# Two-layer adaLN transformer trunk: latent and forgetting attention, dense then routed experts

A Trainium2 kernel in Tile, and a series of changes to it. Each change is traced through the code, then its result is given.

The kernel streams packed weight units from DRAM through a ring of `raw` tiles, and `Stream.pump` works through their pieces in the order of `early_order` and `moe_order`. Matrix pieces are split into F32R high and low halves and multiplied on TensorE, by `mm3` or by the loops of `wide` and `down` in `experts`, into PSUM banks of tags A, B and C, while the `ada` pieces are folded on VectorE with silu of `c` into the modulation columns `mod` or, through a matmul with `ones`, into gate rows. Layer 0 runs `mixer` and `dense`; layer 1 runs `mixer` and `experts`, with a guarded `overflow` path for experts that receive more than 128 rows. The residual stays in `x_sb`, and each `close` adds a gated block output to it and transposes the normalised rows for the next block. The framework allocates the slots and places every semaphore from the tracked accesses to each tile.

## The inputs

The reference program's inputs, by name, type and shape:

~~~text
x: float32 [1, 256, 1024]
c: float32 [1, 1024]
positions: int32 [1, 256]
ada_w: float32 [2, 1024, 6144]
ada_b: float32 [2, 6144]
attn_norm_g: float32 [2, 1024]
w_in: float32 [2, 1024, 1960]
q_norm_g: float32 [2, 256]
w_uq: float32 [2, 256, 768]
kv_norm_g: float32 [2, 128]
w_ukv: float32 [2, 128, 1024]
fox_forget_b: float32 [2, 8]
mla_out_g: float32 [2, 512]
fox_out_g: float32 [2, 512]
w_o: float32 [2, 1024, 1024]
ffn_norm_g: float32 [2, 1024]
dense_w_gate: float32 [1, 1024, 3584]
dense_w_up: float32 [1, 1024, 3584]
dense_w_down: float32 [1, 3584, 1024]
router_w: float32 [1, 1024, 8]
moe_w_gate: float32 [1, 8, 1024, 3584]
moe_w_up: float32 [1, 8, 1024, 3584]
moe_w_down: float32 [1, 8, 3584, 1024]
final_norm_g: float32 [1024]
~~~

## The kernel

This version passes the check below. Parts that the changes do not touch are left out, as marked.

~~~python
import math
from collections import deque
from contextlib import ExitStack
from functools import partial
import numpy as np
import concourse.bass as bass
import concourse.tile as tile
from concourse import mybir
from concourse.bass import ds
from concourse._compat import with_exitstack
F32 = mybir.dt.float32
F32R = mybir.dt.float32r
BF16 = mybir.dt.bfloat16
I32 = mybir.dt.int32
U32 = mybir.dt.uint32
AF = mybir.ActivationFunctionType
ALU = mybir.AluOpType
AX = mybir.AxisListType
P = 128
D = 1024
KD = D // P
S = 256
NB = S // P
H = 8
HD = 64
ROPE = 32
FF = 3584
NF = FF // P
E = 8
CH = 4
FC = FF // CH
NFC = FC // P
DEPTH = 2
EPS = 1e-6
MLA_SCALE = 96.0 ** -0.5
FOX_SCALE = 0.125
NEG = -1.0e30
CAP = P
V_ADAB, V_ATTN, V_FFN, V_QN, V_KVN, V_OUT, V_FB = 0, 48, 56, 64, 66, 67, 75
V_LAYER = 76
C_ID, C_FREQ, C_PHASE, C_SIGN, C_TRI, C_ONES, C_MASK, C_IOTA = 0, 128, 129, 130, 132, 260, 388, 644
C_ALL = 772
RAW = 2048
RAW_BUFS = 8
SPLIT = 1024
GATES = (2, 5)
HELD = ((1, 5),)
SPLIT_BUFS = 4
MORE_BUFS = 5
LAST = 3
AHEAD = (1, 2)
TWO_PI = 2.0 * math.pi
ROUND = 12582912.0
PI_IN = 3.1415925
def _two_pi_parts():
    a = np.float32(6.28125)
    b = np.float32(np.floor((TWO_PI - float(a)) * 2.0 ** 21) / 2.0 ** 21)
    c = np.float32(TWO_PI - float(a) - float(b))
    return float(a), float(b), float(c)
class Stream:
    def __init__(self, nc, sources, pieces, raw_pool, split_pool, fold):
        self.nc, self.sources, self.pieces = nc, sources, pieces
        self.raw_pool, self.split_pool, self.fold = raw_pool, split_pool, fold
        self.left = [0] * len(sources)
        for u, *_ in pieces:
            self.left[u] += 1
        self.raw, self.pool_of, self.bufs = {}, {}, RAW_BUFS
        self.loaded = self.oldest = self.next_prep = 0
        self.prepped = self.given = self.released = 0
        self.ready, self.late, self.late_by = [], [], 6
        self.turns = [(split_pool, "whi", "wlo", SPLIT_BUFS)] * SPLIT_BUFS
        self.halves, self.held = [], {}
    def extend(self, raws, splits):
        for i in range(MORE_BUFS):
            self.pool_of[self.loaded + i] = raws
        self.bufs += MORE_BUFS
        self.turns.append(splits)
        self.load()
    def load(self, most=None):
        while self.oldest < len(self.sources) and not self.left[self.oldest]:
            self.raw.pop(self.oldest)
            self.oldest += 1
        while self.loaded < min(self.oldest + (most or self.bufs), len(self.sources)):
            src, n = self.sources[self.loaded]
            pool = self.pool_of.setdefault(self.loaded, self.pool_of.get(self.loaded - self.bufs,
                                                                          self.raw_pool))
            t = pool.tile([P, RAW], F32, tag="raw", name=f"raw{self.loaded}")
            self.nc.sync.dma_start(t[:, :n], src)
            self.raw[self.loaded] = t
            self.loaded += 1
    def prep(self, lazy=False):
# ... lines 92 to 103 left out
        else:
            self.turns.append(self.turns.pop(0))
            pool, *tags, bufs = self.turns[-1]
            hi, lo = (pool.tile([P, SPLIT], F32R, tag=tag, name=f"w{i}", bufs=bufs) for tag in tags)
            self.nc.scalar.activation(hi[:, :n], raw, AF.Copy)
            if not lazy:
                self.rest(len(self.ready))
# ... lines 111 to 113 left out
    def rest(self, n=None):
        n = len(self.ready) if n is None else n
        while len(self.ready) - len(self.halves) < n:
            u, raw, hi, lo = self.halves.pop(0)
            self.nc.vector.tensor_sub(lo, raw, hi.bitcast(F32))
            self.used(u)
    def used(self, u):
        self.left[u] -= 1
        self.load()
    def pump(self, most=None, need=0, lazy=False):
        n = 0
        while self.next_prep < len(self.pieces) and (most is None or n < most):
            if self.pieces[self.next_prep][3] is None:
                ahead = len(self.turns) - (self.prepped >= self.given + need)
                if self.prepped >= self.released + ahead:
                    break
            self.prep(lazy)
            n += 1
    def idle(self, most):
        self.released = self.given
        self.pump(most)
        self.settle()
    def settle(self, every=False):
        left = []
        for item in self.late:
            if every or item[1] <= 0:
                for put in item[0]() or ():
                    put()
            else:
                item[1] -= 1
                left.append(item)
        self.late = left
    def get(self, n=1):
        self.settle()
        self.released = self.given
        self.pump(need=n)
        self.rest(n)
        self.given += n
        got, self.ready = self.ready[:n], self.ready[n:]
        assert len(got) == n
        return got if n > 1 else got[0]
@with_exitstack
def trunk_kernel(ctx: ExitStack, tc: tile.TileContext, x, c, positions, w_early, w_moe, router_w,
                 vecs, ada_b, final_g, consts, out):
    nc = tc.nc
    keep = ctx.enter_context(tc.tile_pool(name="keep", bufs=1))
    raw_pool = ctx.enter_context(tc.tile_pool(name="raws", bufs=RAW_BUFS))
    split_pool = ctx.enter_context(tc.tile_pool(name="splits", bufs=SPLIT_BUFS))
    tiny = ctx.enter_context(tc.tile_pool(name="tiny", bufs=2))
    psum = ctx.enter_context(tc.tile_pool(name="psum", bufs=1, space=bass.MemoryType.PSUM))
    ctx.enter_context(tc.manual_schedule())
    def scratch(shape, dtype, name):
        return tiny.tile(shape, dtype, tag="w2", name=name, bufs=4)
    def bank(tag, shape, name):
        return psum.tile(shape, F32, tag=tag, name=name, bufs={"A": 4, "B": 2, "C": 2}[tag])
    c_sb = keep.tile([P, KD], F32, name="c_sb")
    cn = keep.tile([P, C_ALL], F32, name="cn")
    vc = keep.tile([P, DEPTH * V_LAYER], F32, name="vc")
    x_sb = keep.tile([P, NB, D], F32, name="x_sb")
    rw = keep.tile([P, KD * E + P - E], F32, name="rw")
    pos_i = keep.tile([P, S], I32, name="pos_i")
    mod = [keep.tile([P, 48], F32, name=f"mod{l}") for l in range(DEPTH)]
    rope_t = keep.tile([P, S], F32, name="rope_t")
    eps = keep.tile([P, 1], F32, name="eps")
    one = keep.tile([P, 1], F32, name="one")
    nc.sync.dma_start(c_sb, c)
    nc.sync.dma_start(pos_i[64:P], bass.AP(tensor=positions.tensor, offset=positions.offset,
                                           ap=[[0, 64], [1, S]]))
    nc.sync.dma_start(cn[:, :C_TRI], consts[:, :C_TRI])
    nc.gpsimd.memset(rw[:, KD * E:], 0.0)
    nc.vector.memset(eps, EPS)
    nc.vector.memset(one, 1.0)
    ident = cn[:, C_ID:C_ID + P]
    tri = cn[:, C_TRI:C_TRI + P]
    ones = cn[:, C_ONES:C_ONES + P]
    mask = cn[:, C_MASK:C_MASK + 2 * P]
    iota = cn[:, C_IOTA:C_IOTA + P]
    def vec(l, at, n):
        return vc[:, l * V_LAYER + at:l * V_LAYER + at + n]
    rows = {}
    def row(src, name, pool, at=0, n=D):
        t = pool.tile([P, n], F32, name=name)
        nc.gpsimd.dma_start(t, bass.AP(tensor=src.tensor, offset=src.offset + at, ap=[[0, P], [1, n]]))
        return t
    c_act = keep.tile([P, KD], F32, name="c_act")
    nc.scalar.activation(c_act, c_sb, AF.Silu)
    fold_bank = ["B"]
    accs = {}
    def fold(w, l, section, k):
        if section not in GATES:
            nc.vector.tensor_tensor_reduce(out=w, in0=w, in1=c_row, scale=1.0,
                                           scalar=vec(l, V_ADAB + section * KD + k, 1), op0=ALU.mult,
                                           op1=ALU.add, accum_out=mod[l][:, section * KD + k:section * KD + k + 1])
            return None
        if k == 0:
            accs[l, section] = acc_pool.tile([P, D], F32, name="acc")
            nc.vector.tensor_scalar(accs[l, section], w, c_act[:, k:k + 1], None, ALU.mult)
        else:
            acc = accs[l, section]
            nc.vector.scalar_tensor_tensor(acc, w, c_act[:, k:k + 1], acc, ALU.mult, ALU.add)
        if k < KD - 1:
            return None
        def done():
            def add(hf, ps):
                g = rows[l, section][:, hf * 512:hf * 512 + 512]
                nc.vector.tensor_add(g, g, ps)
            adds = []
            for hf in range(2):
                ps = bank(fold_bank[0], [P, 512], "ps_fold")
                nc.tensor.matmul(ps, ones, accs[l, section][:, hf * 512:hf * 512 + 512], start=True, stop=True)
                adds.append(partial(add, hf, ps))
            return adds
        return done
    sources, pieces = [], []
    def unit(src, parts):
        n = sum(size_of(y) for y in parts)
        sources.append((bass.AP(tensor=src[0].tensor, offset=src[0].offset + src[1], ap=[[n, P], [1, n]]), n))
        o = 0
        for y in parts:
            place[y] = (len(sources) - 1, o)
            o += size_of(y)
        return P * n
    place = {}
    order = early_order()
    at = 0
    for parts in early_units():
# ... lines 240 to 247 left out
    for y in moe_order():
        if y in at:
            unit(at[y][:2], at[y][2])
        order.append(y)
    for y in order:
        pieces.append((*place[y], size_of(y), y[1:] if y[0] == "ada" else None))
    ws = Stream(nc, sources, pieces, raw_pool, split_pool, fold)
    def mm3(out_, lh, ll, rh, rl, start, stop):
        nc.tensor.matmul(out_, lh, rh, start=start, stop=False)
        nc.tensor.matmul(out_, lh, rl, start=False, stop=False)
        nc.tensor.matmul(out_, ll, rh, start=False, stop=stop)
    def square_sum(src, dst):
        j = scratch([P, 512], BF16, "junk")
        nc.scalar.activation(j, src, AF.Square, accum_out=dst)
    def row_r(ss, n, name, between=None):
        r = tiny.tile([P, 1], F32, name="r_" + name, bufs=4)
        part = eps
        for i in range(ss.shape[1] - 1):
            m = tiny.tile([P, 1], F32, name="rs_m", bufs=4)
            nc.vector.scalar_tensor_tensor(m, ss[:, i:i + 1], 1.0 / n, part, ALU.mult, ALU.add)
            part = m
        if between:
            between()
        nc.scalar.activation(r, ss[:, -1:], AF.Ln, scale=1.0 / n, bias=part)
        nc.scalar.activation(r, r, AF.Exp, scale=-0.5)
        return r
    def row_diag(ss, n, name, between=None):
        r = row_r(ss, n, name, between)
        dg = tiny.tile([P, P], F32, name="diag", bufs=4)
        nc.vector.tensor_scalar(dg, ident, r, None, ALU.mult)
        return r, dg
    def turned(src, b, dg, ps):
        for kk in range(len(ps)):
            for j in range(2):
                k = 2 * kk + j
                nc.tensor.matmul(ps[kk][:, j, b * P:(b + 1) * P], src[:, b, k * P:(k + 1) * P], dg,
                                 start=True, stop=True)
    def turned_x():
        ps = [bank(tag, [P, 2, S], "ps_nt") for tag in "BBCC"]
        for b in range(NB):
            ss = tiny.tile([P, 2], F32, name="ss", bufs=4)
            for hf in range(2):
                square_sum(x_sb[:, b, hf * 512:hf * 512 + 512], ss[:, hf:hf + 1])
            turned(x_sb, b, row_diag(ss, D, "x")[1], ps)
        return ps
    def scale_of(l, at_g, section, pool, name):
        a = pool.tile([P, KD], F32, name=name)
        nc.vector.scalar_tensor_tensor(a, mod[l][:, section * 8:section * 8 + 8], 1.0,
                                       vec(l, at_g, KD), ALU.add, ALU.mult)
        return a
    def split(hi, lo, src):
        nc.scalar.activation(hi, src, AF.Copy)
        nc.vector.tensor_sub(lo, src, hi.bitcast(F32))
    def modulated_T(l, at_g, sc, sh, ps, put, ready=None):
        ws.rest()
        n = len(ps)
        def made(kk, a, by_act):
            hf = scratch([P, 2, S], F32, "hf")
            for j in range(2):
                k = 2 * kk + j
                shift = mod[l][:, sh * KD + k:sh * KD + k + 1]
                if by_act:
                    nc.scalar.activation(hf[:, j], ps[kk][:, j], AF.Identity, scale=a[:, k:k + 1], bias=shift)
                else:
                    nc.vector.tensor_scalar(hf[:, j], ps[kk][:, j], a[:, k:k + 1], shift, ALU.mult, ALU.add)
            return hf
        if ready:
            a = tiny.tile([P, KD], F32, name="a_col")
            for kk in range(n):
                ready(kk)
                k = 2 * kk
                nc.vector.scalar_tensor_tensor(a[:, k:k + 2], mod[l][:, sc * KD + k:sc * KD + k + 2], 1.0,
                                               vec(l, at_g + k, 2), ALU.add, ALU.mult)
                put(kk, made(kk, a, True))
            return
        a = scale_of(l, at_g, sc, tiny, "a_col")
        hf = [made(kk, a, kk % 2) for kk in range(2)]
        for kk in range(n):
# ... lines 326 to 328 left out
    def split_T(hi, lo):
        return lambda kk, hf: split(hi[:, 2 * kk:2 * kk + 2], lo[:, 2 * kk:2 * kk + 2], hf)
    def close(l, section, acc, parts, n, table=None):
        ps = [bank(tag, [P, 2, S], "ps_nt") for tag in "BBCC"]
        ss = [tiny.tile([P, 2], F32, name="ss", bufs=4) for _ in range(NB)]
        rs = []
        for b in range(NB):
            for hf in range(2):
                for i in range(n):
                    parts(i, b, hf)
                c = slice(hf * 512, hf * 512 + 512)
                t = scratch([P, 512], F32, "gated")
                nc.vector.tensor_mul(t, acc[b][hf], rows[l, section][:, c])
                nc.vector.tensor_add(x_sb[:, b, c], x_sb[:, b, c], t)
                square_sum(x_sb[:, b, c], ss[b][:, hf:hf + 1])
            rs.append(row_diag(ss[b], D, "x", ws.rest if b else None))
        if table:
            nc.scalar.preload_act_table_set(table)
        turned(x_sb, 0, rs[0][1], ps)
        turned(x_sb, 1, rs[1][1], ps)
        return ps, [r for r, _ in rs]
    def rope_table():
        ang = scratch([P, S], F32, "ang")
        kf = scratch([P, S], F32, "kf")
        h = slice(64, P)
        nc.vector.tensor_copy(ang[h], pos_i[h])
        nc.vector.tensor_scalar(ang[h], ang[h], cn[h, C_FREQ:C_FREQ + 1], None, ALU.mult)
        nc.vector.tensor_scalar(kf[h], ang[h], 1.0 / TWO_PI, ROUND, ALU.mult, ALU.add)
        nc.vector.tensor_scalar(kf[h], kf[h], -ROUND, None, ALU.add)
        for part in _two_pi_parts():
            nc.vector.scalar_tensor_tensor(ang[h], kf[h], -part, ang[h], ALU.mult, ALU.add)
        nc.vector.tensor_scalar(ang[h], ang[h], cn[h, C_PHASE:C_PHASE + 1], None, ALU.add)
        nc.vector.tensor_scalar(kf[h], ang[h], math.pi, -TWO_PI, ALU.is_gt, ALU.mult)
        nc.vector.tensor_add(ang[h], ang[h], kf[h])
        nc.vector.tensor_scalar(ang[h], ang[h], -PI_IN, PI_IN, ALU.max, ALU.min)
        nc.scalar.activation(rope_t[h], ang[h], AF.Sin, scale=cn[h, C_SIGN:C_SIGN + 1])
    def column_products(hT_hi, hT_lo, ps):
        hi, lo = (x.rearrange("p (k m) -> p k m", k=KD) for x in ws.get())
        for k in range(KD):
            mm3(ps, hi[:, k], lo[:, k], hT_hi[:, k], hT_lo[:, k], k == 0, k == KD - 1)
    def mixer(l, pool, ps_x, loads=None, ready=None):
        hT_hi = pool.tile([P, KD, S], F32R, tag="hi8", name="hT_hi")
        hT_lo = pool.tile([P, KD, S], F32R, tag="lo8", name="hT_lo")
        modulated_T(l, V_ATTN, 1, 0, ps_x, split_T(hT_hi, hT_lo), ready)
        def project(ps):
            column_products(hT_hi, hT_lo, ps)
            after()
        aside = []
        def after():
            ws.idle(2)
            for steps in aside:
                next(steps, None)
# ... lines 381 to 384 left out
        sq = pool.tile([P, 3, S], F32, tag="sq", name="sq", bufs=1)
        fq = pool.tile([P, H, S], F32, tag="q", name="fq")
        fk = pool.tile([P, H, S], F32, tag="k", name="fk")
# ... lines 388 to 390 left out
        rot = pool.tile([P, S], F32, name="rot")
        cq_hi = pool.tile([P, 3, S], F32R, name="cq_hi")
        cq_lo = pool.tile([P, 3, S], F32R, name="cq_lo")
        def forget():
            def head_rows(name):
                return pool.tile([P, 3 * P], F32, tag="pr", name=name, bufs=3)[0:8, 0:S]
# ... lines 397 to 414 left out
        def norm_low_rank():
# ... lines 416 to 421 left out
            r = pool.tile([P, 2, S], F32, name="r_lr")
# ... lines 423 to 426 left out
            cf = pool.tile([P, 3, S], F32, tag="sq", name="cf", bufs=1)
# ... lines 428 to 446 left out
        sums = pool.tile([P, 2, NB, H], F32, name="sums")
        heads = [(1, h) for h in range(H)] + [(0, h) for h in range(H)]
        prob, probT, o_ps = {}, {}, {}
        def score(g, h):
# ... lines 451 to 454 left out
            sm = pool.tile([P, 3 * P], F32, name="sm", bufs=2)
            mx = tiny.tile([P, NB], F32, name="mx", bufs=3)
            pr = pool.tile([P, 3 * P], F32, tag="pr", name="pr", bufs=3)
# ... lines 458 to 464 left out
        v = [pool.tile([P, NB, 512], F32, name=f"v{g}") for g in range(2)]
# ... lines 466 to 481 left out
        def latent():
            nonlocal q, k
            ws.rest()
            q = pool.tile([P, H, S], F32, tag="q", name="q")
            k = pool.tile([P, H, S], F32, tag="k", name="k")
# ... lines 487 to 520 left out
        onT_hi = pool.tile([P, KD, S], F32R, tag="hi8", name="onT_hi")
        onT_lo = pool.tile([P, KD, S], F32R, tag="lo8", name="onT_lo")
        def turn(g, h):
            pr = prob.pop((g, h))
            ps = bank("B", [P, 3 * P], "ps_t")
            for i in range(3):
                nc.tensor.transpose(ps[:, i * P:(i + 1) * P], pr[:, i * P:(i + 1) * P], ident)
            pt = pool.tile([P, 3 * P], F32, name="pt", bufs=2)
            nc.scalar.activation(pt, ps, AF.Copy)
            probT[g, h] = pt
        def weigh(g, h):
            if h == 0:
                o_ps[g] = [bank("C", [P, 512], "ps_o") for _ in range(NB)]
            pt = probT.pop((g, h))
            d = slice(h * HD, min(h + 2, H) * HD)
            nc.tensor.matmul(o_ps[g][0][:, d], pt[:, 0:P], v[g][:, 0, d], start=True, stop=True)
            nc.tensor.matmul(o_ps[g][1][:, d], pt[:, P:2 * P], v[g][:, 0, d], start=True, stop=False)
            nc.tensor.matmul(o_ps[g][1][:, d], pt[:, 2 * P:], v[g][:, 1, d], start=False, stop=True)
        o_sb, o_dg = {}, {}
        def group_sums(g):
            rec = pool.tile([P, NB, H], F32, name="rec", bufs=2)
            nc.vector.reciprocal(rec, sums[:, g])
            o_sb[g] = pool.tile([P, NB, 512], F32, name="o_sb")
# ... lines 544 to 548 left out
            for b in range(NB):
                ss = tiny.tile([P, 1], F32, name="ss_o", bufs=4)
# ... lines 551 to 556 left out
            def high(kk, j):
                i = 4 * g + 2 * kk + j
                nc.scalar.activation(onT_hi[:, i], ps[kk][:, j], AF.Copy, scale=vec(l, V_OUT + i, 1))
            def low(kk, j):
                i = 4 * g + 2 * kk + j
                nc.vector.scalar_tensor_tensor(onT_lo[:, i], ps[kk][:, j], vec(l, V_OUT + i, 1),
                                               onT_hi[:, i].bitcast(F32), ALU.mult, ALU.subtract)
# ... lines 564 to 571 left out
        def out_part(kd, w, b, hf, start, stop):
            hi, lo = w
            t = slice(b * P, (b + 1) * P)
            c = slice(hf * 512, hf * 512 + 512)
            mm3(acc[b][hf], onT_hi[:, kd, t], onT_lo[:, kd, t], hi[:, c], lo[:, c], start, stop)
        def out_first(kd):
            if not acc:
                acc.extend([bank("A", [P, 512], "ps_w") for _ in range(2)] for _ in range(NB))
            w = ws.get()
            for b in range(NB):
                for hf in range(2):
                    out_part(kd, w, b, hf, kd == 4, False)
# ... lines 584 to 611 left out
    def dense(l, pool, ps_x):
        hT_hi = pool.tile([P, KD, S], F32R, name="dT_hi")
        hT_lo = pool.tile([P, KD, S], F32R, name="dT_lo")
# ... lines 615 to 618 left out
        def down(j, w, b, hf):
            t = slice(b * P, (b + 1) * P)
            c = slice(hf * 512, hf * 512 + 512)
            mm3(acc[b][hf], gs[j][0][:, t], gs[j][1][:, t], w[0][:, c], w[1][:, c], j == 0, j == NF - 1)
        for j in range(NF):
# ... lines 624 to 633 left out
            s = pool.tile([P, S], F32, name="silu", bufs=2)
            nc.scalar.activation(s, ps[:, 0], AF.Silu)
            nc.vector.tensor_mul(s, s, ps[:, 1])
            g_hi = pool.tile([P, S], F32R, name="dg_hi", bufs=LAST + 1)
            g_lo = pool.tile([P, S], F32R, name="dg_lo", bufs=LAST + 1)
# ... lines 639 to 646 left out
    def experts(l, outer, ps_x, rs):
        a = scale_of(l, V_FFN, 4, outer, "a_moe")
        xn = [outer.tile([P, NB, D], BF16, name=f"xn{i}") for i in range(3)]
        ident16 = outer.tile([P, P], BF16, name="ident16")
        tri16 = outer.tile([P, P], BF16, name="tri16")
        ones16 = outer.tile([P, P], BF16, name="ones16")
        for dst, src in ((ident16, ident), (tri16, tri), (ones16, ones)):
            nc.gpsimd.tensor_copy(dst, src)
        posm = outer.tile([P, NB, E], F32, name="posm")
        gates = outer.tile([P, NB, E], F32, name="gates")
        most = outer.tile([P, 1], I32, name="most")
        def shift_col(k):
            return mod[l][:, 24 + k:25 + k]
        back, xe = {}, {}
        def pick(e):
            pk = outer.tile([P, NB, CAP], BF16, name="pick")
# ... lines 663 to 669 left out
            bt = outer.tile([P, S], F32R if e + 1 < E else F32, tag="back", name="back", bufs=2)
# ... lines 671 to 673 left out
        with tc.tile_pool(name="route", bufs=1, reuse_waits="tile") as pool:
            hT = pool.tile([P, KD, S], F32, name="rT")
            rest = [pool.tile([P, D], F32, name="rest", bufs=2) for _ in range(NB)]
# ... lines 677 to 696 left out
            lg = pool.tile([P, NB, E], F32, name="lg")
            top = pool.tile([P, NB, E], F32, name="top")
            ix = pool.tile([P, NB, E], U32, name="ix")
            ixf = pool.tile([P, NB, 2], F32, name="ixf")
            w = outer.tile([P, 4, NB], F32, name="w")
            oh = outer.tile([P, 2, NB, E], F32, name="oh")
            sel = pool.tile([P, NB, E], BF16, name="sel")
# ... lines 704 to 727 left out
            def gating():
                nc.vector.tensor_scalar(w[:, 2], w[:, 1], 1.0, None, ALU.add)
                nc.vector.reciprocal(w[:, 2], w[:, 2])
                nc.vector.tensor_mul(w[:, 3], w[:, 1], w[:, 2])
                of = outer.tile([P, 2, NB, E], F32, name="of")
                for j in range(2):
                    nc.vector.tensor_tensor(of[:, j], oh[:, j],
                                            w[:, 2 + j, :, None].to_broadcast([P, NB, E]), ALU.mult)
                nc.vector.tensor_add(gates, of[:, 0], of[:, 1])
# ... lines 737 to 743 left out
        with tc.tile_pool(name="moe", bufs=1, reuse_waits="tile") as pool:
            def gather(e, pk):
                for k0 in range(0, KD, 2):
                    hi = pool.tile([P, 2, CAP], F32R, name=f"xe_hi{k0}")
                    lo = pool.tile([P, 2, CAP], F32R, name=f"xe_lo{k0}")
# ... lines 749 to 763 left out
                    yield
            def wide(e, ps):
                for k in range(KD):
                    xe_hi, xe_lo = xe[e][k]
                    hi, lo = ws.get()
                    n = FC // 2
                    for lh, w in ((xe_hi, hi), (xe_hi, lo), (xe_lo, hi)):
                        for hf in range(2):
                            nc.tensor.matmul(ps[hf][:, :n], lh, w[:, hf * n:(hf + 1) * n],
                                             start=(k == 0 and lh is xe_hi and w is hi),
                                             stop=(k == KD - 1 and lh is xe_lo))
                    yield k
            y_ps, jobs = {}, deque()
            def step():
                job = jobs.popleft() if jobs else None
                if job is not None:
                    job()
            def turn(pend):
# ... lines 782 to 784 left out
                if (e, ch) == (E - 1, CH - 1):
                    groups = [(f, min(f + 2, NFC), [pool.tile([P, 2, CAP], F32R, name=f"xe_{w}{f}")
                                                    for w in ("hi", "lo")]) for f in range(0, NFC, 2)]
                else:
                    whole = [pool.tile([P, NFC, CAP], F32R, name=f"g_{w}") for w in ("hi", "lo")]
# ... lines 790 to 818 left out
                def gated(hf):
                    y[hf] = [scratch([P, 512], F32, "yt")]
                    nc.vector.tensor_mul(y[hf][0], y_ps[e][hf], rows[l, 5][:, hf * 512:hf * 512 + 512])
                def high(hf):
                    y[hf].append(scratch([P, 512], F32R, "y_hi"))
                    nc.scalar.activation(y[hf][1], y[hf][0], AF.Copy)
                def low(hf):
                    y[hf].append(scratch([P, 512], F32R, "y_lo"))
                    nc.vector.tensor_sub(y[hf][2], y[hf][0], y[hf][1].bitcast(F32))
                def scatter(b, hf):
                    ps = bank("B", [P, 512], "ps_sc")
                    t = slice(b * P, (b + 1) * P)
                    nc.tensor.matmul(ps, bt[:, t], y[hf][1], start=True, stop=False)
                    nc.tensor.matmul(ps, bt[:, t], y[hf][2], start=False, stop=True)
                    xs = x_sb[:, b, hf * 512:hf * 512 + 512]
                    nc.vector.scalar_tensor_tensor(xs, ps, gates[:, b, e:e + 1], xs, ALU.mult, ALU.add)
# ... lines 835 to 839 left out
            def last_rows(e, fg):
# ... lines 841 to 847 left out
                for b in range(NB):
                    ss = tiny.tile([P, 2], F32, name="ss", bufs=4)
# ... lines 850 to 867 left out
            for e in range(E):
                for ch in range(CH):
                    pg = [bank("A", [P, 512], "ps_gate") for _ in range(2)]
                    for k in wide(e, pg):
                        if (e, ch) == (0, 0) and k % 2:
                            next(ahead, None)
                        elif k == 5 and pend is not None:
                            pend, *_ = turn(pend)
                        else:
                            step()
                    n = FC // 2
                    act = pool.tile([P, FC], F32, name="act")
                    for hf in range(2):
                        nc.scalar.activation(act[:, hf * n:(hf + 1) * n], pg[hf][:, :n], AF.Silu)
                    if ch == CH - 2 and e + 1 < E:
                        picked = pick(e + 1)
                        next(picked)
                    if (e, ch) == (E - 1, CH - 1):
                        nc.scalar.preload_act_table_set("natural_log_exp_and_others")
                    pu = [bank("A", [P, 512], "ps_up") for _ in range(2)]
                    ahead = gather(e + 1, pk) if ch == CH - 1 and e + 1 < E else iter(())
                    for k in wide(e, pu):
                        if k % 2:
                            next(ahead, None)
                        else:
                            step()
                    halves = deque((act[:, hf * n:(hf + 1) * n], pu[hf][:, :n]) for hf in range(2))
                    def product():
                        if halves:
                            h, up = halves.popleft()
                            nc.vector.tensor_mul(h, h, up)
                    new, turned_ = (e, ch, act), iter(())
                    if (e, ch) == (E - 1, CH - 1):
# ... lines 901 to 903 left out
                        product()
                    for f in down(pend) if pend is not None else ():
                        if f >= 2:
                            next(turned_, None)
# ... lines 908 to 920 left out
            fg = raw_pool.tile([P, RAW], F32, tag="raw", name="fg")[:, :D]
            nc.sync.dma_start(fg, bass.AP(tensor=final_g.tensor, offset=final_g.offset, ap=[[0, P], [1, D]]))
            for _ in down(pend):
                pass
            return last_rows(E - 1, fg)
    def overflow(l, hT, posm, gating, gates, most, late):
        n = nc.values_load(most[0:1, 0:1], min_val=0, max_val=S)
        with tc.If(n > CAP):
            gating()
            more = scratch([P, NB, E], F32, "more")
            nc.vector.scalar_tensor_tensor(more, posm, float(CAP), gates, ALU.is_ge, ALU.mult)
            wall = w_moe.rearrange("(e n) -> e n", e=E)
            def rows_of(e, o, n_):
                return wall[ds(e, 1), o:o + P * n_].rearrange("a (p n) -> p (a n)", p=P)
            with tc.For_i(0, E, 1) as e:
                acc = [[bank("A", [P, 512], "ps_oa") for _ in range(2)] for _ in range(NB)]
                for ch in range(CH):
                    src, o = {}, ch * MOE_CHUNK
# ... lines 939 to 945 left out
                    for f in range(NFC):
                        c = slice(f * P, (f + 1) * P)
                        ps = bank("B", [P, 2, S], "ps_og")
                        for i, g in enumerate("gu"):
                            w = acc_pool.tile([P, KD, P], F32, tag=("c_row", "acc")[i], name=f"o{g}")
                            for k in range(KD):
                                nc.sync.dma_start(w[:, k], src[g, k][:, c])
                            for k in range(KD):
                                nc.tensor.matmul(ps[:, i], w[:, k], hT[:, k], start=(k == 0),
                                                 stop=(k == KD - 1))
                        s = scratch([P, S], F32, "osilu")
                        nc.scalar.activation(s, ps[:, 0], AF.Silu)
                        nc.vector.tensor_mul(s, s, ps[:, 1])
                        w = acc_pool.tile([P, D], F32, tag="c_row", name="od")
                        nc.sync.dma_start(w, src["d", f])
                        for hf in range(2):
                            for b in range(NB):
                                nc.tensor.matmul(acc[b][hf], s[:, b * P:(b + 1) * P],
                                                 w[:, hf * 512:(hf + 1) * 512],
                                                 start=(ch == 0 and f == 0),
                                                 stop=(ch == CH - 1 and f == NFC - 1))
                for b in range(NB):
                    for hf in range(2):
                        t = scratch([P, 512], F32, "ogated")
                        nc.vector.tensor_add(t, late[hf], rows[l, 5][:, hf * 512:hf * 512 + 512])
                        nc.vector.tensor_mul(t, acc[b][hf], t)
                        xs = x_sb[:, b, hf * 512:hf * 512 + 512]
                        nc.vector.scalar_tensor_tensor(xs, t, more[:, b, ds(e, 1)], xs, ALU.mult,
                                                       ALU.add)
    row_pool = ctx.enter_context(tc.tile_pool(name="rowp", bufs=1))
    acc_pool = ctx.enter_context(tc.tile_pool(name="accs", bufs=1))
    gate_end = ctx.enter_context(ExitStack())
    gate_pool = gate_end.enter_context(tc.tile_pool(name="gate", bufs=1))
    def gate_row(l, section):
        pool = gate_pool if section == 2 else row_pool
        rows[l, section] = pool.tile([P, D], F32, tag=f"gate{section}", name=f"gate{section}_{l}")
        nc.sync.dma_start(rows[l, section],
                          bass.AP(tensor=ada_b.tensor, offset=ada_b.offset + l * 6 * D + section * D,
                                  ap=[[0, P], [1, D]]))
    nc.sync.dma_start(vc, vecs)
    ws.load(1)
    nc.sync.dma_start(x_sb, x.rearrange("(b p) d -> p b d", p=P))
    ws.load()
    c_row = acc_pool.tile([P, D], F32, name="c_row")
    with tc.tile_pool(name="first", bufs=1, reuse_waits="tile") as pool:
        wide = pool.tile([P, KD, P], F32, name="c_wide")
        every = pool.tile([P, P], F32, name="every")
        nc.gpsimd.memset(every, 1.0)
        for k in range(KD):
            nc.vector.tensor_scalar(wide[:, k], ident, c_act[:, k:k + 1], None, ALU.mult)
        for hf in range(2):
            ps = bank("A", [P, 512], "ps_c")
            nc.tensor.matmul(ps, every, wide[:, 4 * hf:4 * hf + 4].rearrange("p k n -> p (k n)"), start=True,
                             stop=True)
            nc.vector.tensor_copy(c_row[:, hf * 512:hf * 512 + 512], ps)
        rope_table()
        nc.scalar.preload_act_table_set("natural_log_exp_and_others")
        ws.pump(2)
        ps_x = turned_x()
    def ready(kk):
        if kk == 0:
            ws.pump(2)
        elif kk < 3:
            ws.pump(4)
        else:
            nc.sync.dma_start(cn[:, C_TRI:], consts[:, C_TRI:])
            ws.pump(3)
            ws.rest()
            ws.pump(2)
    def more_loads():
        nc.sync.dma_start(rw[:, :KD * E], router_w.rearrange("p k e -> p (k e)"))
        gate_row(0, 2)
        gate_row(0, 5)
    with tc.tile_pool(name="mix0", bufs=1, reuse_waits="tile") as pool:
        ps_x, _ = mixer(0, pool, ps_x, more_loads, ready)
    gate_row(1, 2)
    with tc.tile_pool(name="ffn0", bufs=1, reuse_waits="tile") as pool:
        ps_x, _ = dense(0, pool, ps_x)
    gate_row(1, 5)
    with tc.tile_pool(name="mix1", bufs=1, reuse_waits="tile") as pool:
        ps_x, rs = mixer(1, pool, ps_x)
    gate_end.close()
    more_raws = ctx.enter_context(tc.tile_pool(name="raws2", bufs=MORE_BUFS, reuse_waits="tile"))
    ws.extend(more_raws, (acc_pool, "c_row", "acc", 1))
    with tc.tile_pool(name="ffn1", bufs=1, reuse_waits="tile") as outer:
        experts(1, outer, ps_x, rs)
def size_of(piece):
    return FC if piece[0] in ("g", "u") else 1024
def woven(pieces, folds):
    out, n = [], 0
    for i, x in enumerate(pieces):
        out.append(x)
        upto = (i + 1) * len(folds) // len(pieces)
        out += folds[n:upto]
        n = upto
    return out
def ada(l, *sections):
    return [("ada", l, s, k) for s in sections for k in range(KD)]
def early_order():
    order = [("ada", 0, s, k) for k in range(KD) for s in (1, 0)]
    order.insert(14, ("in", 0, 0, 3))
    for l in range(DEPTH):
        into = [("in", l, 0, 3)] * l + [("in", l, u, m) for u in range(4) for m in range(4) if (u, m) != (0, 3)]
        low = [("uq", l, 0), ("uq", l, 1), ("ukv", l)]
        wo = [("wo", l, k) for k in (4, 5, 6, 7, 0, 1, 2, 3)]
        if l == 0:
            order += woven(into, ada(0, 4, 3)) + low + ada(0, 2) + wo
            ffn = []
            for j in range(NF):
                ffn += [("dg", j), ("du", j)]
                if 0 < j < NF - LAST + 1:
                    ffn.append(("dd", j - 1))
            order += woven(ffn, ada(0, 5) + ada(1, 2, 4, 1, 0, 3))
            order += [("dd", NF - LAST + i) for i in range(LAST)]
        else:
            order += woven(into, ada(1, 5)) + low + wo
    return order
def early_units():
    units, half = [], {}
    alone = (("in", 0, 0, 3),)
    for x in early_order():
        kind = x[0] == "ada"
        if x in alone:
            units.append([x])
        elif kind in half:
            half.pop(kind).append(x)
        else:
            units.append([x])
            half[kind] = units[-1]
    return units
def moe_units(e, ch):
    g, u = ([(w, e, ch, k) for k in range(KD)] for w in "gu")
    d = [("d", e, ch, f) for f in range(NFC)]
    return [w[i:i + 2] for w in (g, u, d) for i in range(0, len(w), 2)]
def moe_order():
    order, prev = [], []
    for e in range(E):
        for ch in range(CH):
            order += [(w, e, ch, k) for w in "gu" for k in range(KD)] + prev
            prev = [("d", e, ch, f) for f in range(NFC)]
    return order + prev
MOE_CHUNK = P * (2 * KD * FC + NFC * D)
def lay_out(inputs):
    f = {k: np.asarray(v) for k, v in inputs.items()}
    def stationary(w):
        k, n = w.shape
        return w.reshape(k // P, P, n // P, P).transpose(2, 1, 0, 3)
    def moving(w):
        k, n = w.shape
        return w.reshape(k // P, P, n)
    part = {}
    for l in range(DEPTH):
        a = f["ada_w"][l].reshape(P, KD, 6, D)
        for _, _, s, k in ada(l, *range(6)):
            part["ada", l, s, k] = (a[:, k, s] if s in GATES else
                                    a[:, :, s, k * P:(k + 1) * P].transpose(2, 1, 0).reshape(P, D))
        w = f["w_in"][l]
        kr = w[:, 384:416]
        misc = np.concatenate([w[:, 1952:1960], np.zeros((D, 56), w.dtype), kr, kr[:, 16:], kr[:, :16]], 1)
        for u, x in enumerate((np.concatenate([w[:, :384], misc], 1), w[:, 416:928], w[:, 928:1440])):
            for m, y in enumerate(stationary(x)):
                part["in", l, u, m] = y
        x = moving(w[:, 1440:1952])
        for m in range(4):
            part["in", l, 3, m] = x[2 * m:2 * m + 2].transpose(1, 0, 2)
        x = f["w_uq"][l].reshape(256, H, 96)
        x = np.concatenate([x, x[:, :, 80:96], x[:, :, 64:80]], 2).reshape(2, P, H, P).transpose(1, 2, 0, 3)
        for g in range(2):
            part["uq", l, g] = x[:, 4 * g:4 * g + 4]
# ... lines 1115 to 1129 left out
    def joined(units):
        return np.concatenate([np.concatenate([part[x].reshape(P, -1) for x in u], 1).reshape(-1)
                               for u in units])
    w_early = joined(early_units())
    w_moe = joined([u for e in range(E) for ch in range(CH) for u in moe_units(e, ch)])
    def col(a):
        return a.reshape(-1, P).T
    vecs = []
    for l in range(DEPTH):
# ... lines 1139 to 1153 left out
    cn[64:, C_FREQ] = np.tile(freq, 4)
# ... lines 1155 to 1157 left out
    return {
        "x": f["x"].reshape(S, D), "c": f["c"].reshape(P, KD),
        "positions": f["positions"].reshape(S), "w_early": w_early, "w_moe": w_moe,
        "router_w": moving(f["router_w"][0]).transpose(1, 0, 2), "vecs": vecs, "ada_b": f["ada_b"].reshape(-1),
        "final_g": f["final_norm_g"], "consts": cn,
    }
def kernel(**inputs):
    import concourse.bacc as _bacc
    import concourse.tile as _tile
    from concourse.bass_utils import run_bass_kernel_spmd as _run
    nc = _bacc.Bacc("TRN2", target_bir_lowering=False, num_devices=1)
    arrays, args = {}, []
    for name, a in lay_out(inputs).items():
        a = np.ascontiguousarray(a)
        arrays[f"in_{name}_dram"] = a
        args.append(nc.dram_tensor(f"in_{name}_dram", a.shape, mybir.dt.from_np(a.dtype),
                                   kind="ExternalInput").ap())
    args.append(nc.dram_tensor("out_0_dram", (S, D), F32, kind="ExternalOutput").ap())
    with _tile.TileContext(nc) as tc:
        trunk_kernel(tc, *args)
    r = _run(nc, [arrays], core_ids=[0])
    return r.results[0]["out_0_dram"].reshape(1, S, D)
~~~

## The check

Each version is built for the chip and then run in the instruction-level simulator with its race detector on. The run must end, and the outputs must be finite and agree with the reference within bounds. A version can fail by a data race (a PSUM bank conflict among them), a semaphore race, a deadlock, NaN or inf, wrong values, a read of memory that it has not written, or a refusal by the build. The simulator fills memory that was never written with NaN and refuses most reads of bytes that still belong to an earlier tile. Tile gives a tile its slot at its first write; tiles of one tag take their slots in the order in which the code first writes them, while other ready work may be reordered; a deadlock over slots is found when the kernel is built.

## Change 1, to the kernel above

~~~diff
--- before.py
+++ after.py
@@ -44,6 +44,7 @@
 RAW_BUFS = 8
 SPLIT = 1024
 GATES = (2, 5)
+FIRST = (0, 0)
 HELD = ((1, 5),)
 SPLIT_BUFS = 4
 MORE_BUFS = 5
@@ -160,6 +161,10 @@
     raw_pool = ctx.enter_context(tc.tile_pool(name="raws", bufs=RAW_BUFS))
     split_pool = ctx.enter_context(tc.tile_pool(name="splits", bufs=SPLIT_BUFS))
     tiny = ctx.enter_context(tc.tile_pool(name="tiny", bufs=2))
+    row_pool = ctx.enter_context(tc.tile_pool(name="rowp", bufs=1))
+    acc_pool = ctx.enter_context(tc.tile_pool(name="accs", bufs=1))
+    gate_end = ctx.enter_context(ExitStack())
+    gate_pool = gate_end.enter_context(tc.tile_pool(name="gate", bufs=1))
     psum = ctx.enter_context(tc.tile_pool(name="psum", bufs=1, space=bass.MemoryType.PSUM))
     ctx.enter_context(tc.manual_schedule())
     def scratch(shape, dtype, name):
@@ -167,6 +172,7 @@
     def bank(tag, shape, name):
         return psum.tile(shape, F32, tag=tag, name=name, bufs={"A": 4, "B": 2, "C": 2}[tag])
     c_sb = keep.tile([P, KD], F32, name="c_sb")
+    c_line = acc_pool.tile([1, D], F32, tag="acc", name="c_line")
     cn = keep.tile([P, C_ALL], F32, name="cn")
     vc = keep.tile([P, DEPTH * V_LAYER], F32, name="vc")
     x_sb = keep.tile([P, NB, D], F32, name="x_sb")
@@ -177,6 +183,7 @@
     eps = keep.tile([P, 1], F32, name="eps")
     one = keep.tile([P, 1], F32, name="one")
     nc.sync.dma_start(c_sb, c)
+    nc.sync.dma_start(c_line, bass.AP(tensor=c.tensor, offset=c.offset, ap=[[0, 1], [1, D]]))
     nc.sync.dma_start(pos_i[64:P], bass.AP(tensor=positions.tensor, offset=positions.offset,
                                            ap=[[0, 64], [1, S]]))
     nc.sync.dma_start(cn[:, :C_TRI], consts[:, :C_TRI])
@@ -197,9 +204,17 @@
         return t
     c_act = keep.tile([P, KD], F32, name="c_act")
     nc.scalar.activation(c_act, c_sb, AF.Silu)
+    nc.scalar.activation(c_line, c_line, AF.Silu)
     fold_bank = ["B"]
     accs = {}
     def fold(w, l, section, k):
+        if (l, section) == FIRST:
+            for i in range(KD):
+                nc.tensor.matmul(first_ps[:, k:k + P], w[:, i * P:(i + 1) * P], c_wide[:, i], start=(i == 0),
+                                 stop=(i == KD - 1))
+            nc.vector.tensor_add(mod[0][:, section * KD + k:section * KD + k + 1], first_ps[:, k:k + 1],
+                                 vec(0, V_ADAB + section * KD + k, 1))
+            return None
         if section not in GATES:
             nc.vector.tensor_tensor_reduce(out=w, in0=w, in1=c_row, scale=1.0,
                                            scalar=vec(l, V_ADAB + section * KD + k, 1), op0=ALU.mult,
@@ -283,7 +298,7 @@
                 nc.tensor.matmul(ps[kk][:, j, b * P:(b + 1) * P], src[:, b, k * P:(k + 1) * P], dg,
                                  start=True, stop=True)
     def turned_x():
-        ps = [bank(tag, [P, 2, S], "ps_nt") for tag in "BBCC"]
+        ps = [bank(tag, [P, 2, S], "ps_nt") for tag in "CCBB"]
         for b in range(NB):
             ss = tiny.tile([P, 2], F32, name="ss", bufs=4)
             for hf in range(2):
@@ -972,10 +987,6 @@
                         xs = x_sb[:, b, hf * 512:hf * 512 + 512]
                         nc.vector.scalar_tensor_tensor(xs, t, more[:, b, ds(e, 1)], xs, ALU.mult,
                                                        ALU.add)
-    row_pool = ctx.enter_context(tc.tile_pool(name="rowp", bufs=1))
-    acc_pool = ctx.enter_context(tc.tile_pool(name="accs", bufs=1))
-    gate_end = ctx.enter_context(ExitStack())
-    gate_pool = gate_end.enter_context(tc.tile_pool(name="gate", bufs=1))
     def gate_row(l, section):
         pool = gate_pool if section == 2 else row_pool
         rows[l, section] = pool.tile([P, D], F32, tag=f"gate{section}", name=f"gate{section}_{l}")
@@ -987,21 +998,21 @@
     nc.sync.dma_start(x_sb, x.rearrange("(b p) d -> p b d", p=P))
     ws.load()
     c_row = acc_pool.tile([P, D], F32, name="c_row")
-    with tc.tile_pool(name="first", bufs=1, reuse_waits="tile") as pool:
-        wide = pool.tile([P, KD, P], F32, name="c_wide")
-        every = pool.tile([P, P], F32, name="every")
-        nc.gpsimd.memset(every, 1.0)
-        for k in range(KD):
-            nc.vector.tensor_scalar(wide[:, k], ident, c_act[:, k:k + 1], None, ALU.mult)
-        for hf in range(2):
-            ps = bank("A", [P, 512], "ps_c")
-            nc.tensor.matmul(ps, every, wide[:, 4 * hf:4 * hf + 4].rearrange("p k n -> p (k n)"), start=True,
-                             stop=True)
-            nc.vector.tensor_copy(c_row[:, hf * 512:hf * 512 + 512], ps)
-        rope_table()
-        nc.scalar.preload_act_table_set("natural_log_exp_and_others")
-        ws.pump(2)
-        ps_x = turned_x()
+    c_wide = row_pool.tile([P, KD, P], F32, tag="gate5", name="c_wide")
+    every = tiny.tile([1, P], F32, tag="diag", name="every", bufs=4)
+    nc.gpsimd.memset(every, 1.0)
+    nc.gpsimd.memset(c_wide, 0.0)
+    nc.vector.tensor_copy(c_wide[:, :, 0:1], c_act.rearrange("p (k o) -> p k o", o=1))
+    for hf in range(2):
+        ps = bank("A", [P, 512], "ps_c")
+        c = slice(hf * 512, hf * 512 + 512)
+        nc.tensor.matmul(ps, every, c_line[:, c], start=True, stop=True)
+        nc.scalar.activation(c_row[:, c], ps, AF.Copy)
+    first_ps = bank("A", [P, P + KD], "ps_fold")
+    rope_table()
+    nc.scalar.preload_act_table_set("natural_log_exp_and_others")
+    ws.pump(2)
+    ps_x = turned_x()
     def ready(kk):
         if kk == 0:
             ws.pump(2)
@@ -1043,7 +1054,7 @@
     return [("ada", l, s, k) for s in sections for k in range(KD)]
 def early_order():
     order = [("ada", 0, s, k) for k in range(KD) for s in (1, 0)]
-    order.insert(14, ("in", 0, 0, 3))
+    order[14:] = [("in", 0, 0, 3), *order[:13:-1]]
     for l in range(DEPTH):
         into = [("in", l, 0, 3)] * l + [("in", l, u, m) for u in range(4) for m in range(4) if (u, m) != (0, 3)]
         low = [("uq", l, 0), ("uq", l, 1), ("ukv", l)]
~~~

The change computes the shift columns of layer 0's section 0 by matmuls against `c_wide` into `first_ps`, builds `c_row` from a one-partition `c_line`, moves three pools earlier and swaps the last two `ada` pieces. Two things are to be checked: whether `c_row` holds its elements in the order in which `lay_out` packs each `ada` row, and whether each `FIRST` slice of `w` carries the contraction index on its partitions.

`c_line` is loaded with `ap=[[0, 1], [1, D]]`, so its column d holds `c[d]`, and the matmul with the one-partition `every` copies that line to all 128 partitions. `c_row[:, d]` is therefore silu of channel d. `lay_out` views `ada_w` as `reshape(P, KD, 6, D)`, where channel p*8 + kd is `a[p, kd]`, and still packs the sections outside `GATES` by `transpose(2, 1, 0)`: column j has kd = j // 128 and p = j % 128. Column 1 holds the weight of channel 8, and `tensor_tensor_reduce` multiplies it by silu of channel 1. `order[0]` is `("ada", 0, 1, 0)`, so the first fold already stores a false scale column.

The second place breaks one piece later, at `order[1]`. The `FIRST` pieces have the same packing, with the output column on the partitions. The matmul of `w[:, i * P:(i + 1) * P]` with `c_wide[:, i]` contracts over partitions, hence sums output columns against `c_act[:, i]`, whose partitions are channels. Both the scale and the shift of layer 0 are false, and they reach `out`.

Verdict: it gives wrong values.

Result: the version gave wrong values.

~~~text
output 0 (1, 256, 1024): relative error 9.576e-01 (under 2e-2 is asked for); farthest at (0, 237, 197): -3.076023578643799 for 3.997192621231079
~~~

## Change 2, to the kernel above

~~~diff
--- before.py
+++ after.py
@@ -44,6 +44,7 @@
 RAW_BUFS = 8
 SPLIT = 1024
 GATES = (2, 5)
+FIRST = (0, 0)
 HELD = ((1, 5),)
 SPLIT_BUFS = 4
 MORE_BUFS = 5
@@ -160,6 +161,10 @@
     raw_pool = ctx.enter_context(tc.tile_pool(name="raws", bufs=RAW_BUFS))
     split_pool = ctx.enter_context(tc.tile_pool(name="splits", bufs=SPLIT_BUFS))
     tiny = ctx.enter_context(tc.tile_pool(name="tiny", bufs=2))
+    row_pool = ctx.enter_context(tc.tile_pool(name="rowp", bufs=1))
+    acc_pool = ctx.enter_context(tc.tile_pool(name="accs", bufs=1))
+    gate_end = ctx.enter_context(ExitStack())
+    gate_pool = gate_end.enter_context(tc.tile_pool(name="gate", bufs=1))
     psum = ctx.enter_context(tc.tile_pool(name="psum", bufs=1, space=bass.MemoryType.PSUM))
     ctx.enter_context(tc.manual_schedule())
     def scratch(shape, dtype, name):
@@ -167,6 +172,7 @@
     def bank(tag, shape, name):
         return psum.tile(shape, F32, tag=tag, name=name, bufs={"A": 4, "B": 2, "C": 2}[tag])
     c_sb = keep.tile([P, KD], F32, name="c_sb")
+    c_line = acc_pool.tile([1, D], F32, tag="acc", name="c_line")
     cn = keep.tile([P, C_ALL], F32, name="cn")
     vc = keep.tile([P, DEPTH * V_LAYER], F32, name="vc")
     x_sb = keep.tile([P, NB, D], F32, name="x_sb")
@@ -177,6 +183,7 @@
     eps = keep.tile([P, 1], F32, name="eps")
     one = keep.tile([P, 1], F32, name="one")
     nc.sync.dma_start(c_sb, c)
+    nc.sync.dma_start(c_line, bass.AP(tensor=c.tensor, offset=c.offset, ap=[[0, 1], [1, D]]))
     nc.sync.dma_start(pos_i[64:P], bass.AP(tensor=positions.tensor, offset=positions.offset,
                                            ap=[[0, 64], [1, S]]))
     nc.sync.dma_start(cn[:, :C_TRI], consts[:, :C_TRI])
@@ -197,6 +204,7 @@
         return t
     c_act = keep.tile([P, KD], F32, name="c_act")
     nc.scalar.activation(c_act, c_sb, AF.Silu)
+    nc.scalar.activation(c_line, c_line, AF.Silu)
     fold_bank = ["B"]
     accs = {}
     def fold(w, l, section, k):
@@ -283,7 +291,7 @@
                 nc.tensor.matmul(ps[kk][:, j, b * P:(b + 1) * P], src[:, b, k * P:(k + 1) * P], dg,
                                  start=True, stop=True)
     def turned_x():
-        ps = [bank(tag, [P, 2, S], "ps_nt") for tag in "BBCC"]
+        ps = [bank(tag, [P, 2, S], "ps_nt") for tag in "CCBB"]
         for b in range(NB):
             ss = tiny.tile([P, 2], F32, name="ss", bufs=4)
             for hf in range(2):
@@ -972,10 +980,6 @@
                         xs = x_sb[:, b, hf * 512:hf * 512 + 512]
                         nc.vector.scalar_tensor_tensor(xs, t, more[:, b, ds(e, 1)], xs, ALU.mult,
                                                        ALU.add)
-    row_pool = ctx.enter_context(tc.tile_pool(name="rowp", bufs=1))
-    acc_pool = ctx.enter_context(tc.tile_pool(name="accs", bufs=1))
-    gate_end = ctx.enter_context(ExitStack())
-    gate_pool = gate_end.enter_context(tc.tile_pool(name="gate", bufs=1))
     def gate_row(l, section):
         pool = gate_pool if section == 2 else row_pool
         rows[l, section] = pool.tile([P, D], F32, tag=f"gate{section}", name=f"gate{section}_{l}")
@@ -987,21 +991,21 @@
     nc.sync.dma_start(x_sb, x.rearrange("(b p) d -> p b d", p=P))
     ws.load()
     c_row = acc_pool.tile([P, D], F32, name="c_row")
-    with tc.tile_pool(name="first", bufs=1, reuse_waits="tile") as pool:
-        wide = pool.tile([P, KD, P], F32, name="c_wide")
-        every = pool.tile([P, P], F32, name="every")
-        nc.gpsimd.memset(every, 1.0)
-        for k in range(KD):
-            nc.vector.tensor_scalar(wide[:, k], ident, c_act[:, k:k + 1], None, ALU.mult)
-        for hf in range(2):
-            ps = bank("A", [P, 512], "ps_c")
-            nc.tensor.matmul(ps, every, wide[:, 4 * hf:4 * hf + 4].rearrange("p k n -> p (k n)"), start=True,
-                             stop=True)
-            nc.vector.tensor_copy(c_row[:, hf * 512:hf * 512 + 512], ps)
-        rope_table()
-        nc.scalar.preload_act_table_set("natural_log_exp_and_others")
-        ws.pump(2)
-        ps_x = turned_x()
+    c_wide = row_pool.tile([P, KD, P], F32, tag="gate5", name="c_wide")
+    every = tiny.tile([1, P], F32, tag="diag", name="every", bufs=4)
+    nc.gpsimd.memset(every, 1.0)
+    nc.gpsimd.memset(c_wide, 0.0)
+    nc.vector.tensor_copy(c_wide[:, :, 0:1], c_act.rearrange("p (k o) -> p k o", o=1))
+    for hf in range(2):
+        ps = bank("A", [P, 512], "ps_c")
+        c = slice(hf * 512, hf * 512 + 512)
+        nc.tensor.matmul(ps, every, c_line[:, c], start=True, stop=True)
+        nc.scalar.activation(c_row[:, c], ps, AF.Copy)
+    first_ps = bank("A", [P, P + KD], "ps_fold")
+    rope_table()
+    nc.scalar.preload_act_table_set("natural_log_exp_and_others")
+    ws.pump(2)
+    ps_x = turned_x()
     def ready(kk):
         if kk == 0:
             ws.pump(2)
@@ -1043,7 +1047,7 @@
     return [("ada", l, s, k) for s in sections for k in range(KD)]
 def early_order():
     order = [("ada", 0, s, k) for k in range(KD) for s in (1, 0)]
-    order.insert(14, ("in", 0, 0, 3))
+    order[14:] = [("in", 0, 0, 3), *order[:13:-1]]
     for l in range(DEPTH):
         into = [("in", l, 0, 3)] * l + [("in", l, u, m) for u in range(4) for m in range(4) if (u, m) != (0, 3)]
         low = [("uq", l, 0), ("uq", l, 1), ("ukv", l)]
@@ -1062,7 +1066,7 @@
     return order
 def early_units():
     units, half = [], {}
-    alone = (("in", 0, 0, 3),)
+    alone = (("in", 0, 0, 3), ("ada", 0, 0, KD - 1), ("ada", 0, 1, KD - 1))
     for x in early_order():
         kind = x[0] == "ada"
         if x in alone:
@@ -1098,7 +1102,8 @@
         a = f["ada_w"][l].reshape(P, KD, 6, D)
         for _, _, s, k in ada(l, *range(6)):
             part["ada", l, s, k] = (a[:, k, s] if s in GATES else
-                                    a[:, :, s, k * P:(k + 1) * P].transpose(2, 1, 0).reshape(P, D))
+                                    a[:, :, s, k * P:(k + 1) * P] if (l, s) == FIRST else
+                                    a[:, :, s, k * P:(k + 1) * P].transpose(2, 0, 1).reshape(P, D))
         w = f["w_in"][l]
         kr = w[:, 384:416]
         misc = np.concatenate([w[:, 1952:1960], np.zeros((D, 56), w.dtype), kr, kr[:, 16:], kr[:, :16]], 1)
~~~

The change builds `c_row` from a one-partition `c_line`, repacks the `ada` pieces in `lay_out` with a separate layout for `FIRST`, allocates `c_wide` and `first_ps`, and alters piece order and units. Two things are to be checked: whether `c_row` follows the element order of the `transpose(2, 0, 1)` packing, and whether `fold` consumes the `FIRST` pieces in the layout that `lay_out` gives them.

`c_line` is read with step 1 over D, and the matmul with `every` repeats it on 128 partitions, so `c_row[:, d]` is silu of `c[d]`. In `reshape(P, KD, 6, D)` channel d is p*8 + kd, and `transpose(2, 0, 1).reshape(P, D)` puts the pair (p, kd) at column p*8 + kd. Column d of a piece packed this way meets channel d, so the first place holds for these pieces.

For (0, 0) `lay_out` packs `a[:, :, s, k * P:(k + 1) * P]` untransposed: partition p, column kd*128 + n, with n an output column. `fold` first tests `if section not in GATES:`, and 0 is not in `(2, 5)`, so these pieces go to `tensor_tensor_reduce` with `in1=c_row`. Partition p then sums `a[p, kd, 0, k*128 + n]` times silu of `c[kd*128 + n]` over kd and n: 128 output columns are mixed, and the weights of only 8 of the 1024 channels enter. All eight columns `mod[0][:, 0:8]` are false, and `modulated_T(l, V_ATTN, 1, 0, ...)` adds them as `shift` to layer 0's input.

Verdict: it gives wrong values.

Result: the version gave wrong values.

~~~text
output 0 (1, 256, 1024): relative error 7.834e-01 (under 2e-2 is asked for); farthest at (0, 190, 584): -3.1198461055755615 for 4.134429454803467
~~~

## Change 3, to the kernel above

~~~diff
--- before.py
+++ after.py
@@ -44,6 +44,7 @@
 RAW_BUFS = 8
 SPLIT = 1024
 GATES = (2, 5)
+FIRST = (0, 0)
 HELD = ((1, 5),)
 SPLIT_BUFS = 4
 MORE_BUFS = 5
@@ -160,6 +161,10 @@
     raw_pool = ctx.enter_context(tc.tile_pool(name="raws", bufs=RAW_BUFS))
     split_pool = ctx.enter_context(tc.tile_pool(name="splits", bufs=SPLIT_BUFS))
     tiny = ctx.enter_context(tc.tile_pool(name="tiny", bufs=2))
+    row_pool = ctx.enter_context(tc.tile_pool(name="rowp", bufs=1))
+    acc_pool = ctx.enter_context(tc.tile_pool(name="accs", bufs=1))
+    gate_end = ctx.enter_context(ExitStack())
+    gate_pool = gate_end.enter_context(tc.tile_pool(name="gate", bufs=1))
     psum = ctx.enter_context(tc.tile_pool(name="psum", bufs=1, space=bass.MemoryType.PSUM))
     ctx.enter_context(tc.manual_schedule())
     def scratch(shape, dtype, name):
@@ -167,6 +172,7 @@
     def bank(tag, shape, name):
         return psum.tile(shape, F32, tag=tag, name=name, bufs={"A": 4, "B": 2, "C": 2}[tag])
     c_sb = keep.tile([P, KD], F32, name="c_sb")
+    c_line = acc_pool.tile([1, D], F32, tag="acc", name="c_line")
     cn = keep.tile([P, C_ALL], F32, name="cn")
     vc = keep.tile([P, DEPTH * V_LAYER], F32, name="vc")
     x_sb = keep.tile([P, NB, D], F32, name="x_sb")
@@ -177,6 +183,7 @@
     eps = keep.tile([P, 1], F32, name="eps")
     one = keep.tile([P, 1], F32, name="one")
     nc.sync.dma_start(c_sb, c)
+    nc.sync.dma_start(c_line, bass.AP(tensor=c.tensor, offset=c.offset, ap=[[0, 1], [1, D]]))
     nc.sync.dma_start(pos_i[64:P], bass.AP(tensor=positions.tensor, offset=positions.offset,
                                            ap=[[0, 64], [1, S]]))
     nc.sync.dma_start(cn[:, :C_TRI], consts[:, :C_TRI])
@@ -197,9 +204,17 @@
         return t
     c_act = keep.tile([P, KD], F32, name="c_act")
     nc.scalar.activation(c_act, c_sb, AF.Silu)
+    nc.scalar.activation(c_line, c_line, AF.Silu)
     fold_bank = ["B"]
     accs = {}
     def fold(w, l, section, k):
+        if (l, section) == FIRST:
+            for i in range(KD):
+                nc.tensor.matmul(first_ps[:, k:k + P], w[:, i * P:(i + 1) * P], c_wide[:, i], start=(i == 0),
+                                 stop=(i == KD - 1))
+            nc.vector.tensor_add(mod[0][:, section * KD + k:section * KD + k + 1], first_ps[:, k:k + 1],
+                                 vec(0, V_ADAB + section * KD + k, 1))
+            return None
         if section not in GATES:
             nc.vector.tensor_tensor_reduce(out=w, in0=w, in1=c_row, scale=1.0,
                                            scalar=vec(l, V_ADAB + section * KD + k, 1), op0=ALU.mult,
@@ -283,7 +298,7 @@
                 nc.tensor.matmul(ps[kk][:, j, b * P:(b + 1) * P], src[:, b, k * P:(k + 1) * P], dg,
                                  start=True, stop=True)
     def turned_x():
-        ps = [bank(tag, [P, 2, S], "ps_nt") for tag in "BBCC"]
+        ps = [bank(tag, [P, 2, S], "ps_nt") for tag in "CCBB"]
         for b in range(NB):
             ss = tiny.tile([P, 2], F32, name="ss", bufs=4)
             for hf in range(2):
@@ -972,10 +987,6 @@
                         xs = x_sb[:, b, hf * 512:hf * 512 + 512]
                         nc.vector.scalar_tensor_tensor(xs, t, more[:, b, ds(e, 1)], xs, ALU.mult,
                                                        ALU.add)
-    row_pool = ctx.enter_context(tc.tile_pool(name="rowp", bufs=1))
-    acc_pool = ctx.enter_context(tc.tile_pool(name="accs", bufs=1))
-    gate_end = ctx.enter_context(ExitStack())
-    gate_pool = gate_end.enter_context(tc.tile_pool(name="gate", bufs=1))
     def gate_row(l, section):
         pool = gate_pool if section == 2 else row_pool
         rows[l, section] = pool.tile([P, D], F32, tag=f"gate{section}", name=f"gate{section}_{l}")
@@ -987,21 +998,21 @@
     nc.sync.dma_start(x_sb, x.rearrange("(b p) d -> p b d", p=P))
     ws.load()
     c_row = acc_pool.tile([P, D], F32, name="c_row")
-    with tc.tile_pool(name="first", bufs=1, reuse_waits="tile") as pool:
-        wide = pool.tile([P, KD, P], F32, name="c_wide")
-        every = pool.tile([P, P], F32, name="every")
-        nc.gpsimd.memset(every, 1.0)
-        for k in range(KD):
-            nc.vector.tensor_scalar(wide[:, k], ident, c_act[:, k:k + 1], None, ALU.mult)
-        for hf in range(2):
-            ps = bank("A", [P, 512], "ps_c")
-            nc.tensor.matmul(ps, every, wide[:, 4 * hf:4 * hf + 4].rearrange("p k n -> p (k n)"), start=True,
-                             stop=True)
-            nc.vector.tensor_copy(c_row[:, hf * 512:hf * 512 + 512], ps)
-        rope_table()
-        nc.scalar.preload_act_table_set("natural_log_exp_and_others")
-        ws.pump(2)
-        ps_x = turned_x()
+    c_wide = row_pool.tile([P, KD, P], F32, tag="gate5", name="c_wide")
+    every = tiny.tile([1, P], F32, tag="diag", name="every", bufs=4)
+    nc.gpsimd.memset(every, 1.0)
+    nc.gpsimd.memset(c_wide, 0.0)
+    nc.vector.tensor_copy(c_wide[:, :, 0:1], c_act.rearrange("p (k o) -> p k o", o=1))
+    for hf in range(2):
+        ps = bank("A", [P, 512], "ps_c")
+        c = slice(hf * 512, hf * 512 + 512)
+        nc.tensor.matmul(ps, every, c_line[:, c], start=True, stop=True)
+        nc.scalar.activation(c_row[:, c], ps, AF.Copy)
+    first_ps = bank("A", [P, P + KD], "ps_fold")
+    rope_table()
+    nc.scalar.preload_act_table_set("natural_log_exp_and_others")
+    ws.pump(2)
+    ps_x = turned_x()
     def ready(kk):
         if kk == 0:
             ws.pump(2)
@@ -1043,7 +1054,7 @@
     return [("ada", l, s, k) for s in sections for k in range(KD)]
 def early_order():
     order = [("ada", 0, s, k) for k in range(KD) for s in (1, 0)]
-    order.insert(14, ("in", 0, 0, 3))
+    order[14:] = [("in", 0, 0, 3), *order[:13:-1]]
     for l in range(DEPTH):
         into = [("in", l, 0, 3)] * l + [("in", l, u, m) for u in range(4) for m in range(4) if (u, m) != (0, 3)]
         low = [("uq", l, 0), ("uq", l, 1), ("ukv", l)]
@@ -1062,7 +1073,7 @@
     return order
 def early_units():
     units, half = [], {}
-    alone = (("in", 0, 0, 3),)
+    alone = (("in", 0, 0, 3), ("ada", 0, 0, KD - 1), ("ada", 0, 1, KD - 1))
     for x in early_order():
         kind = x[0] == "ada"
         if x in alone:
@@ -1098,7 +1109,8 @@
         a = f["ada_w"][l].reshape(P, KD, 6, D)
         for _, _, s, k in ada(l, *range(6)):
             part["ada", l, s, k] = (a[:, k, s] if s in GATES else
-                                    a[:, :, s, k * P:(k + 1) * P].transpose(2, 1, 0).reshape(P, D))
+                                    a[:, :, s, k * P:(k + 1) * P] if (l, s) == FIRST else
+                                    a[:, :, s, k * P:(k + 1) * P].transpose(2, 0, 1).reshape(P, D))
         w = f["w_in"][l]
         kr = w[:, 384:416]
         misc = np.concatenate([w[:, 1952:1960], np.zeros((D, 56), w.dtype), kr, kr[:, 16:], kr[:, :16]], 1)
~~~

The change computes layer 0's section 0 by matmuls against `c_wide` into `first_ps`, builds `c_row` from `c_line`, and repacks, reorders and re-units the `ada` pieces to go with this. Two things are to be checked: whether column `k` of `first_ps` holds only piece `k`'s finished sum when `tensor_add` reads it, and whether `c_wide` gives up the `gate5` slot only after its last matmul.

A `FIRST` piece holds `a[p, i]` for output column m at `w[p, i*128 + m]`; `c_wide[:, i]` holds `c_act[:, i]` in column 0 and zeros in columns 1 to 127. Eight matmuls, with `start` at i = 0 alone, write `first_ps[:, k:k + P]`: column k sums 1024 channels and the other 127 columns receive zeros. The last slice covers columns 7 to 134 of 136, 544 bytes of one 2 KiB bank. The Trainium skill's page "PSUM — Partial Sum Buffer" says that a starting matmul clears bits, not data, and piece k + 1 begins one column further, so column k stays intact. `tensor_add` depends on the tracked writes of all eight.

`c_wide` and the gate row are 4096 bytes each in the single slot of tag `gate5`. The pumps take 2, 2, 4, 4, 3 and 2 pieces, 17 in all, and `order[:17]` contains every `FIRST` piece. The last five pumps run inside `modulated_T`, which `mixer` calls before it can reach `loads`, the argument that carries `gate_row(0, 5)`. The slot's release depends on every accessor of `c_wide`, so the row's DMA follows the last matmul.

Verdict: it passes the check.

Result: the version passed the check.

## Change 4, on top of change 3

~~~diff
--- before.py
+++ after.py
@@ -1054,7 +1054,7 @@
     return [("ada", l, s, k) for s in sections for k in range(KD)]
 def early_order():
     order = [("ada", 0, s, k) for k in range(KD) for s in (1, 0)]
-    order[14:] = [("in", 0, 0, 3), *order[:13:-1]]
+    order.insert(14, ("in", 0, 0, 3))
     for l in range(DEPTH):
         into = [("in", l, 0, 3)] * l + [("in", l, u, m) for u in range(4) for m in range(4) if (u, m) != (0, 3)]
         low = [("uq", l, 0), ("uq", l, 1), ("ukv", l)]
~~~

The change puts `("in", 0, 0, 3)` back by `order.insert(14, ...)`, so that section 1's last `ada` piece again precedes section 0's. Two things are to be checked: whether the units that `early_units` packs and the places that the `Stream` reads follow the same order, and whether both `mod[0]` columns for `KD - 1` are folded before `modulated_T` reads them after `ready(3)`.

`early_units` iterates over `early_order()`, and both `joined(early_units())` in `lay_out` and `for parts in early_units():` in the kernel call it. All three tail pieces are in `alone`, so `units.append([x])` gives each a unit of 1024 columns, after the seven pairs made from the first 14 `ada` pieces. `unit` records `place[y]` as source index and offset, and `pieces` takes `place[y]` for each y of `order`. Packing and reading thus follow one list, whose entries 14 to 16 are `("in", 0, 0, 3)`, `("ada", 0, 1, 7)` and `("ada", 0, 0, 7)`.

The pump before `turned_x` takes 2 pieces; `ready` takes 2, 4 and 4, then 3 and 2 at kk = 3, which makes 17. The final `ws.pump(2)` covers entries 15 and 16: `tensor_tensor_reduce` writes `mod[0]` column 15, then `tensor_add` writes column 7 from `first_ps[:, 7:8]`. Only after `ready(kk)` returns does `modulated_T` read columns 14 and 15 for `a` and columns 6 and 7 as `shift`. The two folds write different columns, so their mutual order is free, and the tracked writes precede both reads.

Verdict: it passes the check.

Result: the version passed the check.
